# A change to a kernel

A Trainium2 kernel in raw Bass. Each change is traced through the code before it is run; then its result is given, and at the end why.

## The inputs

From the reference program:

~~~python
D_MODEL = 1024
BATCH = 1
SEQ = 512
DEPTH = 2
N_A = DEPTH // 2
N_B = DEPTH - N_A
N_HEADS = 16
HEAD_DIM = D_MODEL // N_HEADS
CONV_W = 31
FFN_DIM = 2816
FFN_CONV_W = 3
PLE_DIM = 256
Q_BLOCK = 128
LN_EPS = 1e-5
DN_ALPHA = (2.0 * DEPTH) ** 0.25
DN_BETA = (8.0 * DEPTH) ** -0.25
DEPTH_2 = 1
HEAD_DIM_2 = 64
ROPE_DIM = HEAD_DIM_2 // 4
ROPE_THETA = 500000.0
DIFF_HEADS = 4
DIFF_V_DIM = 2 * HEAD_DIM_2
NSA_HEADS = 8
NSA_KV_HEADS = 2
NSA_GROUP = NSA_HEADS // NSA_KV_HEADS
N_BRANCH = 3
CMP_BLOCK = 32
CMP_STRIDE = 16
CMP_HIDDEN = 4 * HEAD_DIM_2
SEL_BLOCK = 64
SEL_TOP_N = 16
WINDOW = 512
D_FF = 2816
SEL_Q_CHUNK = 64
MIX_WIDTH = DIFF_HEADS * DIFF_V_DIM + NSA_HEADS * HEAD_DIM_2
IN_SIZES = (DIFF_HEADS * 2 * HEAD_DIM_2, DIFF_HEADS * 2 * HEAD_DIM_2, DIFF_HEADS * DIFF_V_DIM,
            NSA_HEADS * HEAD_DIM_2) + (NSA_KV_HEADS * HEAD_DIM_2,) * 6 + (NSA_HEADS * N_BRANCH,)
IN_WIDTH = sum(IN_SIZES)
EPS = 1e-6
NEG_INF = -1e30
FORCE_SCORE = 1e9
def setup_inputs(seed=0):
    out = dict(first_inputs(seed))
    for name, value in second_inputs(seed + 1).items():
        if name != "x":
            out[name + "_2"] = value
    return out
def setup_inputs(seed=0):
    import zlib
    import numpy as np
    out = dict(_drawn_inputs(seed))
    spreads = {}
    factors = {'a_pw1_b': 4.302,
     'a_ln_g': 4.801,
     'a_ln_b': 4.452,
     'ffn_conv_b': 6.452,
     'lambda_k2_2': 40.875,
     'cmp_pe_k_2': 25.554,
     'a_pw2_b': 3.458}
    for name, (base, spread) in spreads.items():
        noise = np.random.default_rng([zlib.crc32(name.encode()), seed]).standard_normal(out[name].shape)
        drawn = base * np.exp(spread * noise) if base else spread * noise
        out[name] = jnp.asarray(drawn.astype(out[name].dtype))
    for name, factor in factors.items():
        out[name] = (out[name] * factor).astype(out[name].dtype)
    return out
~~~

## The kernel

This version passes the check below. Parts that the changes do not touch are left out, as marked.

~~~python
from contextlib import ExitStack
import concourse.bass as bass
from concourse import mybir
F32 = mybir.dt.float32
F32R = mybir.dt.float32r
BF16 = mybir.dt.bfloat16
ACT = mybir.ActivationFunctionType
ALU = mybir.AluOpType
AX_X = mybir.AxisListType.X
P = 128
S = 512
D = 1024
KT = D // P
# ... lines 14 to 18 left out
DVE_TAPS = CONV_W - PE_TAPS - POOL_TAPS
FINISH_AT = 10
FCONV_W = 3
QT = S // P
# ... lines 23 to 25 left out
ALPHA = 4.0 ** 0.25
# ... lines 27 to 44 left out
CHUNK = {}
NCHUNKS = 0
for _n, _k in COUNTS:
    CHUNK[_n] = NCHUNKS
# ... lines 49 to 61 left out
ROWS = ["pw2_b", "mix_g0", "mix_b0", "ffn_g0", "ffn_b0", "mix_g1", "mix_b1", "ffn_g1", "ffn_b1", "ff1_post", "mix_post",
# ... lines 63 to 83 left out
def item_bank(i):
    if i < 2:
        return 4 + i
    return (7, 6, 0)[i % 3] if i < 10 else (6, 7)[i % 2]
# ... lines 88 to 102 left out
def build_block(nc, ws, xT, xN, pT, params, consts, rope, w1, rows, out):
    with ExitStack() as ctx:
        def sb(name, shape, dt=F32):
            return ctx.enter_context(nc.sbuf_tensor(name, shape, dt))
        def sem(name):
            return ctx.enter_context(nc.semaphore(name))
        def overlay(specs):
            with ExitStack() as sub:
                return [sub.enter_context(nc.sbuf_tensor(n, s, d)) for n, s, d in specs]
# ... lines 112 to 114 left out
        xr = sb("xr", [P, QT, D])
        xH = sb("xH", [P, KT, S], F32R)
        xL = sb("xL", [P, KT, S], F32R)
        tmp = sb("tmp", [P, 10, S])
        b_row = sb("b_row", [P, D])
        par = sb("par", [P, NPAR])
        con = sb("con", [P, NCON])
        bcon = sb("bcon", [P, 3 * P], BF16)
        tri = sb("tri", [P, 2, P], F32R)
        rstd, vturn0 = b_row[:, 0:S], b_row[:, S:D]
        st = sb("st", [P, 288])
# ... lines 126 to 132 stand in the diff
        gpad, gH, gL, diagH, diagL, prods, pool_sum, dwH, dwL = overlay([
            ("gpad", [P, 2, GP], F32), ("gH", [P, 2, GP], F32R),
# ... lines 135 to 142 left out
        _, proj, pf, pH, pL = overlay([("pgap", [P, 14848], F32), ("proj", [P, QT, D], F32), ("pf", [P, 2, S], F32),
# ... lines 144 to 153 left out
        flat = tmp[:].rearrange("p a b -> p (a b)")
        prob = flat[:, 0:2 * SCORE_COLS].rearrange("p (m c) -> p m c", m=2)
        pre = flat[:, 2560:3584].rearrange("p (a b) -> p a b", a=2)
        rot = flat[:, 3584:4096]
# ... lines 158 to 165 stand in the diff
            return par[:, bass.ds(PCOL[name] + n, w)]
        def cc(name, w=P):
            return con[:, CCOL[name]:CCOL[name] + w]
        identB, maskSB, maskCB = bcon[:, 0:P], bcon[:, P:2 * P], bcon[:, 2 * P:3 * P]
# ... lines 170 to 176 left out
        x_high = sem("x_high")
        x_ready = sem("x_ready")
# ... lines 179 to 187 left out
        block_done = sem("block_done")
        block_taken = sem("block_taken")
        row_loaded = {n: sem(f"row_{n}") for n in ROWS}
        row_halved = sem("row_halved")
        neg_mean = sem("neg_mean")
        post_sum = sem("post_sum")
# ... lines 194 to 204 stand in the diff
        glu_pad = sem("glu_pad")
        glu_banks_free = sem("glu_banks_free")
# ... lines 207 to 222 left out
        ple_added = sem("ple_added")
# ... lines 224 to 300 left out
        FULL = {n: i for i, n in enumerate(["pw2", "down0", "wo", "down1", "down2", "wout", "down3"])}
        LN_OF = {n: i for i, n in enumerate(["pw2", "down0", "wo", "down1"])}
# ... lines 303 to 309 stand in the diff
        def figure(name, q, k):
            return stat[:, FULL[name] % 2, q, k:k + 1]
        block = ctx.enter_context(nc.Block())
        def fp(ap):
            return ap.bitcast(F32)
        @block.sync
        def _(sp_e):
# ... lines 317 to 375 left out
        def _(pe):
# ... lines 377 to 387 left out
            def first_pair(b0, b1, c):
                pe.wait_ge(low_ready, c + 2)
                for k in range(KT):
                    pe.wait_ge(x_ready, XV["in"] + k + 1)
                    cols = slice(k * P, k * P + P)
                    for i, b in enumerate((b0, b1)):
                        mm = three(b, ((c + i) % SLOTS, cols), xH[:, k, :], xL[:, k, :], k == 0, k == KT - 1)
                        if k == KT - 1:
                            mm.then_inc(chunk_done, 1)
            def by_tokens(bank, slot, half, rh, rl, start, stop):
                w = slice(half * S, half * S + S)
# ... lines 399 to 425 stand in the diff
                                       xL[:, k, HALF[h]], k == 0, k == KT - 1)
                            if h == 1 and k == KT - 1:
                                mm.then_inc(chunk_done, 1)
            def full_product(name, nk, rH, rL, ready, ready_base, banks_free):
                c0 = CHUNK[name]
                def one_k(k, first=False):
                    pe.wait_ge(low_ready, c0 + k + 1)
                    pe.wait_ge(ready, ready_base + k + 1)
# ... lines 434 to 470 left out
            def ffn(inst, xname):
# ... lines 472 to 475 left out
                if inst < 2:
                    pe.wait_ge(ple_sig, 8 * inst + 6)
                    tile_product(ps[4][:], c0, c0 % SLOTS)
# ... lines 479 to 487 stand in the diff
                        pe.wait_ge(h_made, t * 2 + (24 * inst + j + 1))
                        gate_and_up(j, t * 4 + (c0 + 2 * j))
                def banks_free(n):
                    if n == 0:
                        pe.wait_ge(h_made, 24 * inst + 24)
# ... lines 493 to 502 left out
            def ple(layer, xname):
                c0 = CHUNK[f"ple{layer}"]
                full = FULL[("pw2", "wo")[layer]]
                pe.wait_ge(p_ready, layer + 1)
                pe.wait_ge(low_ready, c0 + 2)
                for q in range(2):
# ... lines 509 to 522 stand in the diff
                    for q in qs:
                        t = slice(q * P, q * P + P)
                        for half in range(2):
                            mm = by_tokens(ps[2 * q + half], c % SLOTS, half, xH[:, k, t], xL[:, k, t], k == 0, last)
                            if last and (q, half) != (QT - 1, 1):
                                mm.then_inc(gate_done, 1)
                    return mm
                pe.wait_ge(proj_kept, QT * layer + QT)
# ... lines 531 to 537 stand in the diff
                for k in range(2, KT):
                    pe.wait_ge(x_ready, XV[xname] + KT + k + 1)
# ... lines 540 to 545 left out
            def conv_taps(n):
# ... lines 547 to 550 left out
                bank = ps[4 + j][:]
# ... lines 552 to 616 left out
            def pair(p, j, more, first=False):
# ... lines 618 to 633 left out
                if not more:
                    keep_warm(7, 10)
# ... lines 636 to 643 stand in the diff
                pair(p, p % 2, p < KT - 1, first=p == 0)
            pe.wait_ge(a_ready, 6 * KT)
# ... lines 646 to 784 left out
            def weigh_pair(i):
                j, branch = (i - DIFF_HEADS) // 2, (i - DIFF_HEADS) % 2
                v, bank = (vsN, vwN)[branch], ps[sum_bank(j)]
# ... lines 788 to 799 left out
                for g in range(2):
                    r = slice(DH * g, DH * g + DH)
                    pe.matmul(bank[r, 0:P], v[:, 0, r], turned_block(g, 0, 0), start=False, stop=False,
                              skip_group_check=True)
            def weigh_compressed(j):
                pe.wait_ge(pct_ready, j // 2 + 1)
                r = slice(DH * (j % 2), DH * (j % 2) + DH)
# ... lines 807 to 813 stand in the diff
                pe.matmul(ps[3 + i], cc("swap"), kcvc[:, i, :], start=True, stop=True).then_inc(swapped, 1)
# ... lines 815 to 870 left out
        def _(act):
# ... lines 872 to 876 left out
            def high_after(c, t=0):
                act.wait_ge(chunk_done, t * SLOTS + (c + 1))
                high(c + LEAD, t)
# ... lines 880 to 921 left out
            def load_row(name, to):
                act.dma_start(to, rows[ROWS.index(name)]).then_inc(row_loaded[name], 16)
            steps = [0]
            def inverse_std(name, q, total, to, eps):
                act.activation(figure(name, q, 9), figure(name, q, total), ACT.Ln, scale=1.0 / D,
                               bias=cc("eps", 2)[:, eps:eps + 1]).then_inc(stat_step, 1)
                steps[0] += 1
                act.wait_ge(stat_step, steps[0])
                ins = act.activation(figure(name, q, to), figure(name, q, 9), ACT.Exp, scale=-0.5)
# ... lines 931 to 949 stand in the diff
                else:
                    act.wait_ge(chunk_done, CHUNK[name] + dict(COUNTS)[name])
                act.activation(squares[:], banks[:, 2 * q:2 * q + 2, :].rearrange("p a b -> p (a b)"), ACT.Square,
                               accum_out=figure(name, q, 3)).then_inc(post_sum, 1)
                act.wait_ge(post_sum, QT * FULL[name] + q + 1)
                inverse_std(name, q, 3, 4, 1)
                act.sem_inc(post_std, 1)
# ... lines 957 to 988 stand in the diff
                def keep(q):
                    if q < QT - 1:
                        act.wait_ge(proj_done, (QT - 1) * layer + q + 1)
                    else:
# ... lines 993 to 1016 stand in the diff
                        act.wait_ge(gate_done, 7 * layer + b + 1)
                    else:
                        act.wait_ge(chunk_done, c0 + KT + 2)
                    act.activation(gates[:, b // 2, (b % 2) * S:(b % 2) * S + S], ps[b], ACT.Sigmoid).then_inc(ple_sig, 1)
                high_after(c0 + KT + 1)
            def p_parts(layer):
                act.wait_ge(p_loaded, 16 * layer + 16)
                for k in range(2):
                    act.activation(pH[:, k, :], pf[:, k, :], ACT.Copy).then_inc(p_high, 1)
            def ffn(inst):
# ... lines 1027 to 1030 left out
                with act.Fori(0, FT // 2) as t:
                    for j in range(2):
                        f = t * 2 + j
                        high_after(c0 + 2 * j, t)
                        if inst < 2:
                            act.wait_ge(h_made, t * 2 + (24 * inst + j + 1))
                            act.activation(tmp[:, j, :], ps[4 + 2 * j][:], ACT.Identity,
                                           scale=pc(f"fcw{inst}", f * FCONV_W + 2), bias=pc(f"fcb{inst}", f))\
# ... lines 1039 to 1052 left out
            for n in range(KT):
# ... lines 1054 to 1069 left out
                for i in range(POOL_TAPS):
                    tap = PE_TAPS + i
                    act.activation(prods[:, i, :], gpad[:, j, tap:tap + S], ACT.Copy, scale=pc("dw_w", n * CONV_W + tap))\
                        .then_inc(prod_ready, 1)
            act.preload_act_table_set("natural_log_exp_and_others")
# ... lines 1075 to 1089 stand in the diff
                    act.activation(qT[:, j, :], ps[7][:], ACT.Copy, scale=DH ** -0.5).then_inc(qkv_copied, 1)
                elif which == 1:
                    act.activation(kT[:, j, :], ps[6][:], ACT.Copy).then_inc(qkv_copied, 1)
                else:
                    act.activation(vT[:], ps[7 if p else 5][:], ACT.Copy).then_inc(qkv_copied, 1)
# ... lines 1095 to 1142 left out
            act.sem_inc(q_free, 1)
# ... lines 1144 to 1146 left out
            for p in range(KT):
                pair(p, p % 2, p < KT - 1, first=p == 0)
# ... lines 1149 to 1173 stand in the diff
                act.activation(g_row, g_row, ACT.Copy, scale=0.5).then_inc(row_halved, 1)
            def post_and_pre(name, xname, following):
                high(CHUNK[following] + 1)
# ... lines 1177 to 1190 stand in the diff
            act.wait_ge(chunk_done, CHUNK["down2"] + FT)
            act.dma_start(ropeT[:].rearrange("p a t -> p (a t)"), rope).then_inc(rope_loaded, 16)
            for kv in range(2):
                act.dma_start(w1b[:, kv, :], w1[kv]).then_inc(w1_loaded, 16)
            c0 = CHUNK["hybrid"]
            def copy_turned_item(i):
# ... lines 1197 to 1202 left out
                else:
                    dst = {"vs": vsN[:], "vw": vwN[:], "dv": dvN[:, h % 2, :, :]}[name]
                    ins = act.activation(dst, ps[b].rearrange("p (q g) -> p q g", q=QT), ACT.Copy)
# ... lines 1206 to 1310 left out
        def _(dve):
# ... lines 1312 to 1322 left out
            def conf_norm():
# ... lines 1324 to 1327 left out
                for n in range(KT + 2):
                    if n < KT:
                        dve.tensor_tensor(tmp[:, n, :], tmp[:, n, :], rstd, ALU.mult).then_inc(normed, 1)
                    if n >= 2:
                        dve.wait_ge(affine, 2 * (n - 2) + 2)
                        dve.tensor_tensor(cL[:, n - 2, :], tmp[:, n - 2, :], fp(cH[:, n - 2, :]), ALU.subtract)\
                            .then_inc(c_ready, 1)
            def wait_block(name, q):
                if q < QT - 1:
# ... lines 1337 to 1397 stand in the diff
                    i = dve.tensor_tensor(pL[:, k, :], pf[:, k, :], fp(pH[:, k, :]), ALU.subtract)
# ... lines 1399 to 1410 stand in the diff
                dve.sem_inc(h_made, 2)
                with dve.Fori(0, FT // 2) as t:
                    for j in range(2):
                        f = t * 2 + j
                        if inst < 2:
                            dve.wait_ge(tap2, t * 2 + (FT * inst + j + 1))
# ... lines 1417 to 1433 left out
            steps = DVE_TAPS + 2
# ... lines 1435 to 1440 left out
            for n in range(KT):
# ... lines 1442 to 1449 left out
                for i in range(DVE_TAPS):
# ... lines 1451 to 1456 left out
                    if i == 0:
                        ins = dve.tensor_scalar(sums[0], g, w, pc("dw_b", n), ALU.mult, ALU.add)
                    elif i == 1:
                        ins = dve.tensor_scalar(sums[1], g, w, None, ALU.mult)
                    else:
                        dst = tmp[:, n, :] if i == DVE_TAPS - 1 else sums[i % 2]
                        ins = dve.scalar_tensor_tensor(dst, g, w, sums[i % 2], ALU.mult, ALU.add)
# ... lines 1464 to 1468 left out
                dve.wait_ge(taps, steps * n + DVE_TAPS + 1)
                dve.wait_ge(pool_added, (POOL_TAPS - 1) * (n + 1))
                dve.tensor_tensor(tmp[:, n, :], tmp[:, n, :], pool_sum[:, j, :], ALU.add).then_inc(taps, 1)
            finish_conv(KT - 1)
            conf_norm()
            ple_parts(0)
            dve.wait_ge(xN_loaded, 16)
# ... lines 1476 to 1495 stand in the diff
                    dve.scalar_tensor_tensor(lg[:, h, off:off + w], ps[3 * h + b][:, 0:w], 0.0, lg[:, h, off:off + w],
                                             ALU.max, ALU.add).then_inc(sp_ready, 1)
            def softplus_low(p, h):
                dve.wait_ge(sp_high, p * 2 + (h + 1))
                dve.tensor_tensor(spL[:, h, :], lg[:, h, :], fp(spH[:, h, :]), ALU.subtract).then_inc(sp_low, 1)
            def pair(p):
# ... lines 1502 to 1507 left out
                dve.tensor_tensor(mL[:, m, :].rearrange("p o t -> p (o t)"), ps[6][:],
                                  fp(mH[:, m, :].rearrange("p o t -> p (o t)")), ALU.subtract).then_inc(m_ready, 1)
# ... lines 1510 to 1546 stand in the diff
            dve.wait_ge(lam_steps, 1)
            dve.tensor_reduce(st[:, 128:130], st[:, 0:2 * DH].rearrange("p (a d) -> p a d", a=2), AX_X, ALU.add)\
                .then_inc(lam_steps, 1)
            hybrid0 = CHUNK["hybrid"]
# ... lines 1551 to 1564 left out
            def finish_copy(i):
                dve.wait_ge(swapped, i + 1)
                blk = (blk_k, blk_v)[i]
                for odd in range(2):
                    r = slice(DH * odd, DH * odd + DH)
                    for g in range(2):
                        src = kcvc[r, i, :] if g == odd else ps[3 + i][r, :]
                        src = src.rearrange("p (c s two) -> p s c two", s=8, two=2)
# ... lines 1573 to 1706 left out
            for i in range(DIFF_HEADS, MAPS + 1):
# ... lines 1708 to 1721 left out
                if ends:
                    n = 2 * j - 2
                    dve.wait_ge(x_high, XV["mixer"] + n + 1)
                    dve.scalar_tensor_tensor(xL[:, n, :], ps[sum_bank(j)], pc("subln"), fp(xH[:, n, :]), ALU.mult,
                                             ALU.subtract).then_inc(x_ready, 1)
                    dve.wait_ge(x_high, XV["mixer"] + n + 2)
# ... lines 1728 to 1741 stand in the diff
    def by_output(w):
        n = w.shape[1] // P
        return w.reshape(KT, P, n, P).transpose(2, 1, 0, 3).reshape(n, P, KT * P)
    def by_k(w):
        return w.reshape(w.shape[0] // P, P, D)
# ... lines 1747 to 1750 left out
    at = np.concatenate([[0], np.cumsum(sizes)])
# ... lines 1752 to 1796 left out
    row = {"pw2_b": a["a_pw2_b"][0], "ff1_post": a["ff1_norm_post_2"][0], "mix_post": a["mix_norm_post_2"][0],
           "ff2_post": a["ff2_norm_post_2"][0]}
# ... lines 1799 to 1847 left out
~~~

## The check

Each version is built for the chip and then run in the instruction-level simulator with its race detector on. The run must end, and the outputs must be finite and agree with the reference within bounds. A version can fail by a data race, a semaphore race, a deadlock, NaN or inf, wrong values, a read of memory that it has not written, or a refusal by the build. The simulator fills memory that was never written with NaN and refuses most reads of bytes that still belong to an earlier tile.

## Change 1, to the kernel above

~~~diff
--- before.py
+++ after.py
@@ -126,7 +126,7 @@
         stat = sb("stat", [P, 2, QT, 10])
         sq = [tmp[:, 8, :], tmp[:, 9, :]]
         g_row = tmp[:, 8:10, :].rearrange("p a b -> p (a b)")
-        squares, = overlay([("squares", [P, D], F32)])
+        squares, turner = overlay([("squares", [P, D], F32), ("turner", [P, QT, P], F32)])
         hH, hL = overlay([("hH", [P, FT, S], F32R), ("hL", [P, FT, S], F32R)])
         GP = CONV_W - 1 + S
         cH, cL = overlay([("cH", [P, KT, S], F32R), ("cL", [P, KT, S], F32R)])
@@ -158,8 +158,7 @@
         blk_k = flat[:, 4096:4096 + NC * CMP_BLOCK].rearrange("p (s g c) -> p s g c", s=PAIRS, g=2)
         junk = flat[:, 4096:4096 + S]
         gates = flat[:, 0:QT * D].rearrange("p (q d) -> p q d", q=QT)
-        ring = tmp[:, 0:2, :].rearrange("p a (b t) -> p (a b) t", b=2)
-        scaled_x = flat[:, 1024:4096].rearrange("p (a d) -> p a d", a=3)
+        xg = flat[:, 0:QT * D].rearrange("p (q d) -> p q d", q=QT)
         banks = ctx.enter_context(nc.psum_tensor("banks", [P, 8, 512], F32))
         ps = [banks[:, i, :] for i in range(8)]
         def pc(name, n=0, w=1):
@@ -194,11 +193,10 @@
         pre_sum = sem("pre_sum")
         stat_step = sem("stat_step")
         post_std = sem("post_std")
-        x_unit = sem("x_unit")
-        x_affine = sem("x_affine")
+        x_centred = sem("x_centred")
+        gained = sem("gained")
         x_normed = sem("x_normed")
         x_turned = sem("x_turned")
-        tile_scaled = sem("tile_scaled")
         res_step = sem("res_step")
         xN_loaded = sem("xN_loaded")
         glu_sig = sem("glu_sig")
@@ -303,7 +301,11 @@
         POST_OF = {n: i for i, n in enumerate(["down2", "wout", "down3"])}
         PRE_OF = {n: i for i, n in enumerate(["down1", "down2", "wout"])}
         TURN = {n: i for i, n in enumerate(["mix0", "ffn0", "mix1", "ff1_pre", "mix_pre", "ff2_pre"])}
-        RES_STEPS = [QT, 3 * QT, 5 * QT, 7 * QT]
+        RES_STEPS = [2 * QT, 3 * QT, 4 * QT, 5 * QT]
+        TURN_BANKS = {"mix0": ((4, 5, 6, 7), (4, 5, 6, 7)), "ffn0": ((0, 1, 2, 3), (4, 5, 0, 1))}
+        TURN_BANKS["mix1"] = TURN_BANKS["mix0"]
+        for n in ("ff1_pre", "mix_pre", "ff2_pre"):
+            TURN_BANKS[n] = ((0, 1, 2, 3), (6, 7, 0, 1))
         XV = {"in": 0, "mix0": KT, "ffn0": 3 * KT, "mix1": 5 * KT, "ff1_pre": 7 * KT, "mix_pre": 9 * KT,
               "mixer": 11 * KT, "ff2_pre": 12 * KT}
         HALF = [slice(0, S // 2), slice(S // 2, S)]
@@ -399,27 +401,35 @@
                 pe.matmul(bank, rh, wH[:, slot, w], start=start, stop=False)
                 pe.matmul(bank, rl, wH[:, slot, w], start=False, stop=False)
                 return pe.matmul(bank, rh, wL[:, slot, w], start=False, stop=stop)
-            def turn_half(xname, h, b0, src):
-                i = TURN[xname]
-                pe.wait_ge(x_normed, QT * i + 2 * h + 2)
-                for b in range(4):
-                    for n in (2 * b, 2 * b + 1):
-                        for q in (2 * h, 2 * h + 1):
-                            o = (n % 2) * 2 * P + (q % 2) * P
-                            mm = pe.transpose(ps[b0 + b][:, o:o + P], src(q)[:, n * P:n * P + P], cc("ident"))
-                    mm.then_inc(x_turned, 1)
-            def in_place(q):
+            def turn_block(xname, q, src):
+                h = q // 2
+                pe.wait_ge(x_normed, QT * TURN[xname] + q + 1)
+                for n in range(KT):
+                    bank = ps[TURN_BANKS[xname][h][n // 2]]
+                    o = (n % 2) * 2 * P + (q % 2) * P
+                    mm = pe.matmul(bank[:, o:o + P], src(q)[:, n * P:n * P + P], turner[:, q, :], start=True, stop=True)
+                    if q % 2 and n % 2:
+                        mm.then_inc(x_turned, 1)
+            def centred(name):
+                def src(q):
+                    pe.wait_ge(x_centred, QT * LN_OF[name] + q + 1)
+                    return xg[:, q, :]
+                return src
+            def updated(q):
                 return xr[:, q, :]
-            def in_ring(q):
-                return scaled_x[:, q % 3, :]
-            def first_chunks(outs, c, xname, src, turn_at=KT):
-                turn_half(xname, 0, 0, src)
+            def first_chunks(outs, c, name, xname, src, turn_at, fill):
+                turn_block(xname, 0, src)
+                turn_block(xname, 1, src)
                 pe.wait_ge(low_ready, c + 2)
+                pe.wait_ge(block_taken, 8 * FULL[name] + (8 if xname == "ffn0" else 6))
+                for _ in range(fill):
+                    pe.matmul(outs[0][:, 0:3 * P], identB, bcon[:], start=True, stop=True)
                 for h in range(2):
                     for k in range(KT):
-                        if KT * h + k == turn_at:
-                            pe.wait_ge(tile_scaled, 2 * KT * TURN[xname] + KT)
-                            turn_half(xname, 1, 0, src)
+                        for q in (2, 3):
+                            if KT * h + k == turn_at[q - 2]:
+                                pe.wait_ge(block_taken, 8 * FULL[name] + 8)
+                                turn_block(xname, q, src)
                         pe.wait_ge(x_ready, XV[xname] + KT * h + k + 1)
                         for i, b in enumerate(outs):
                             mm = three(b[:, HALF[h]], ((c + i) % SLOTS, slice(k * P, k * P + P)), xH[:, k, HALF[h]],
@@ -479,9 +489,10 @@
                     tile_product(ps[5][:], c0 + 1, (c0 + 1) % SLOTS)
                     pe.wait_ge(ple_sig, 8 * inst + 8)
                 else:
-                    pe.wait_ge(block_taken, 8 * FULL["down1" if inst == 2 else "wout"] + 6)
-                    first_chunks((ps[4], ps[5]), c0, xname, in_ring)
-                    pe.wait_ge(block_taken, 8 * FULL["down1" if inst == 2 else "wout"] + 8)
+                    if inst == 2:
+                        first_chunks((ps[4], ps[5]), c0, "down1", xname, updated, (6, 8), 8)
+                    else:
+                        first_chunks((ps[4], ps[5]), c0, "wout", xname, updated, (4, 8), 8)
                 gate_and_up(1, c0 + 2)
                 with pe.Fori(1, FT // 2) as t:
                     for j in range(2):
@@ -509,14 +520,17 @@
                     pe.wait_ge(block_taken, 8 * full + 2 * q + 2)
                     project_p(layer, q).then_inc(proj_done, 1)
                 pe.wait_ge(block_taken, 8 * full + 8)
-                turn_half(xname, 0, 4, in_place)
+                src = centred(("pw2", "wo")[layer])
+                turn_block(xname, 0, src)
+                turn_block(xname, 1, src)
                 for q in range(2, QT):
                     pe.wait_ge(proj_kept, QT * layer + q - 1)
                     mm = project_p(layer, q)
                     if q < QT - 1:
                         mm.then_inc(proj_done, 1)
-                pe.wait_ge(tile_scaled, 2 * KT * TURN[xname] + KT)
-                turn_half(xname, 1, 4, in_place)
+                pe.wait_ge(x_ready, XV[xname] + KT)
+                turn_block(xname, 2, src)
+                turn_block(xname, 3, src)
                 def gate(k, qs, last=False):
                     c = c0 + 2 + k
                     pe.wait_ge(low_ready, c + 1)
@@ -531,7 +545,7 @@
                 for k in range(2):
                     pe.wait_ge(x_ready, XV[xname] + k + 1)
                     gate(k, (0, 1))
-                pe.wait_ge(tile_scaled, 2 * KT * TURN[xname] + 2 * KT)
+                pe.wait_ge(x_ready, XV[xname] + 2 * KT)
                 for k in range(2):
                     pe.wait_ge(x_ready, XV[xname] + KT + k + 1)
                     gate(k, (2, 3)).then_inc(chunk_done, 1)
@@ -636,8 +650,7 @@
                 values(p, j)
                 if more:
                     turn_values(p + 1, 1 - j)
-            pe.wait_ge(block_taken, 8 * FULL["down0"] + 8)
-            first_chunks((ps[7], ps[6]), c0, "ffn0", in_place, KT // 2)
+            first_chunks((ps[7], ps[6]), c0, "down0", "ffn0", centred("down0"), (4, 6), 3)
             project(0, 0, 2)
             turn_values(0, 0)
             for p in range(KT):
@@ -807,7 +820,7 @@
                 pe.matmul(ps[sum_bank(j)], vcBD[r, :], pcT[r, j // 2, :], start=False, stop=True,
                           skip_group_check=True).then_inc(o_ready, 1)
             pe.wait_ge(block_taken, 8 * FULL["down2"] + 6)
-            first_chunks((ps[item_bank(0)], ps[item_bank(1)]), c0, "mix_pre", in_ring)
+            first_chunks((ps[item_bank(0)], ps[item_bank(1)]), c0, "down2", "mix_pre", updated, (4, 8), 8)
             project_item(2)
             for i in range(2):
                 pe.wait_ge(item_read[4 + i], 1)
@@ -931,19 +944,18 @@
                 ins.then_inc(stat_step, 1)
                 steps[0] += 1
                 act.wait_ge(stat_step, steps[0])
-            def unit_block(name, q, ready):
-                i = QT * LN_OF[name] + q + 1
-                act.wait_ge(neg_mean, i)
+            def turning_matrix(name, q, std):
+                act.activation(turner[:, q, :], cc("ident"), ACT.Copy, scale=figure(name, q, std)).then_inc(x_normed, 1)
+            def deviation(name, q):
+                act.wait_ge(neg_mean, QT * LN_OF[name] + q + 1)
                 act.activation(squares[:], xr[:, q, :], ACT.Square, bias=figure(name, q, 2),
                                accum_out=figure(name, q, 3)).then_inc(post_sum, 1)
                 act.wait_ge(post_sum, QT * FULL[name] + q + 1)
                 inverse_std(name, q, 3, 4, 0)
-                act.activation(figure(name, q, 5), figure(name, q, 4), ACT.Copy, scale=figure(name, q, 2))\
-                    .then_inc(stat_step, 1)
-                steps[0] += 1
-                act.wait_ge(stat_step, steps[0])
-                act.activation(xr[:, q, :], xr[:, q, :], ACT.Identity, scale=figure(name, q, 4),
-                               bias=figure(name, q, 5)).then_inc(ready, 1)
+                act.sem_inc(post_std, 1)
+            def unit_block(name, q):
+                deviation(name, q)
+                turning_matrix(name, q, 4)
             def post_block(name, q):
                 if q < QT - 1:
                     act.wait_ge(block_done, (QT - 1) * FULL[name] + q + 1)
@@ -957,32 +969,33 @@
             def pre_block(name, xname, q):
                 i = PRE_OF[name]
                 if name == "down1":
-                    act.wait_ge(x_affine, q + 1)
+                    act.wait_ge(res_step, RES_STEPS[2] + q + 1)
                 else:
                     act.wait_ge(block_taken, 8 * FULL[name] + 2 * q + 2)
-                if q == QT - 1:
-                    act.wait_ge(x_turned, 8 * TURN[xname] + 4)
-                act.activation(scaled_x[:, q % 3, :], xr[:, q, :], ACT.Square, accum_out=figure(name, q, 6))\
-                    .then_inc(pre_sum, 1)
+                act.activation(squares[:], xr[:, q, :], ACT.Square, accum_out=figure(name, q, 6)).then_inc(pre_sum, 1)
                 act.wait_ge(pre_sum, QT * i + q + 1)
                 inverse_std(name, q, 6, 7, 1)
-                act.activation(scaled_x[:, q % 3, :], xr[:, q, :], ACT.Copy, scale=figure(name, q, 7))\
-                    .then_inc(x_normed, 1)
-            def high_half(xname, h, at=None):
-                for n in range(KT):
-                    if n == 5 and at:
-                        at()
-                    i = KT * h + n
-                    act.wait_ge(tile_scaled, 2 * KT * TURN[xname] + i + 1)
-                    act.activation(xH[:, n, HALF[h]], ring[:, i % 4, :], ACT.Copy).then_inc(x_high, 1)
-            def layer_norm(name, xname, following):
+                turning_matrix(name, q, 7)
+            def high_tiles(xname, h, lo, hi, shift=None, gain=None):
+                for b in range(lo, hi):
+                    act.wait_ge(x_turned, 8 * TURN[xname] + 4 * h + b + 1)
+                    bank = ps[TURN_BANKS[xname][h][b]]
+                    for n in (2 * b, 2 * b + 1):
+                        if shift:
+                            ins = act.activation(xH[:, n, HALF[h]], bank[:, HALF[n % 2]], ACT.Identity, bias=pc(shift, n))
+                        else:
+                            ins = act.activation(xH[:, n, HALF[h]], bank[:, HALF[n % 2]], ACT.Copy, scale=pc(gain, n))
+                        ins.then_inc(x_high, 1)
+            def layer_norm(name, xname, shift, following):
                 c = CHUNK[following]
                 high(c + 1)
-                for q in range(QT):
-                    unit_block(name, q, x_normed)
+                for q in range(3):
+                    unit_block(name, q)
+                high_tiles(xname, 0, 0, 3, shift=shift)
+                unit_block(name, 3)
+                high_tiles(xname, 0, 3, 4, shift=shift)
                 high_after(c - 1)
-                high_half(xname, 0)
-                high_half(xname, 1)
+                high_tiles(xname, 1, 0, 4, shift=shift)
             def mix_norm(layer):
                 name, xname = ("pw2", "wo")[layer], f"mix{layer}"
                 c0 = CHUNK[f"ple{layer}"]
@@ -993,24 +1006,27 @@
                         act.wait_ge(chunk_done, c0 + 2)
                     act.activation(proj[:, q, :], banks[:, 2 * (q % 2):2 * (q % 2) + 2, :].rearrange("p a b -> p (a b)"),
                                    ACT.Copy).then_inc(proj_kept, 1)
+                if layer == 0:
+                    act.wait_ge(res_step, QT)
+                load_row(f"mix_b{layer}", b_row[:])
                 high(c0 + 1)
                 for q in range(QT):
-                    unit_block(name, q, x_normed)
+                    unit_block(name, q)
                 high_after(c0 - 1)
                 keep(0)
+                high_tiles(xname, 0, 0, 2, shift=f"mix_b{layer}")
+                keep(1)
                 high(c0 + LEAD)
-                keep(1)
-                high_half(xname, 0, lambda: keep(2))
+                high_tiles(xname, 0, 2, 4, shift=f"mix_b{layer}")
+                keep(2)
                 keep(3)
-                high_half(xname, 1)
+                high_tiles(xname, 1, 0, 4, shift=f"mix_b{layer}")
             def ple(layer):
                 c0 = CHUNK[f"ple{layer}"]
-                act.wait_ge(res_step, RES_STEPS[2 * layer])
-                load_row(f"mix_g{layer}", g_row)
-                load_row(f"mix_b{layer}", b_row[:])
                 for i in range(1, KT + 1):
                     high_after(c0 + i)
                 act.preload_act_table(ACT.Sigmoid)
+                act.wait_ge(res_step, RES_STEPS[2 * layer])
                 act.wait_ge(x_ready, XV[f"mix{layer}"] + 2 * KT)
                 for b in range(8):
                     if b < 7:
@@ -1075,15 +1091,16 @@
             conf_norm()
             act.wait_ge(normed, KT)
             load_row("pw2_b", b_row[:])
+            load_row("mix_g0", g_row)
             p_parts(0)
             highs("pw2")
             mix_norm(0)
             ple(0)
-            act.wait_ge(res_step, RES_STEPS[1])
+            act.wait_ge(res_step, RES_STEPS[0])
             load_row("ffn_g0", g_row)
             load_row("ffn_b0", b_row[:])
             ffn(0)
-            layer_norm("down0", "ffn0", "qkv")
+            layer_norm("down0", "ffn0", "ffn_b0", "qkv")
             def copy_qkv(p, j, which):
                 act.wait_ge(chunk_done, CHUNK["qkv"] + 3 * p + which + 1)
                 if which == 0:
@@ -1149,25 +1166,29 @@
             act.wait_ge(m_ready, KT)
             load_p(1)
             p_parts(1)
+            act.wait_ge(res_step, RES_STEPS[1])
+            load_row("mix_g1", g_row)
             highs("wo")
             mix_norm(1)
             ple(1)
-            act.wait_ge(res_step, RES_STEPS[3])
+            act.wait_ge(res_step, RES_STEPS[2])
             load_row("ffn_g1", g_row)
             load_row("ffn_b1", b_row[:])
             ffn(1)
             high(CHUNK["gateup2"] + 1)
-            unit_block("down1", 0, x_unit)
-            unit_block("down1", 1, x_unit)
+            deviation("down1", 0)
+            deviation("down1", 1)
             pre_block("down1", "ff1_pre", 0)
             pre_block("down1", "ff1_pre", 1)
-            unit_block("down1", 2, x_unit)
-            high_after(CHUNK["gateup2"] - 1)
-            unit_block("down1", 3, x_unit)
-            high_half("ff1_pre", 0)
+            deviation("down1", 2)
+            high_tiles("ff1_pre", 0, 0, 2, gain="ff1_pre")
+            deviation("down1", 3)
+            high_tiles("ff1_pre", 0, 2, 4, gain="ff1_pre")
             pre_block("down1", "ff1_pre", 2)
             pre_block("down1", "ff1_pre", 3)
-            high_half("ff1_pre", 1)
+            high_after(CHUNK["gateup2"] - 1)
+            high_tiles("ff1_pre", 1, 0, 4, gain="ff1_pre")
+            act.wait_ge(res_step, RES_STEPS[3])
             load_row("ff1_post", g_row)
             def halve_row(name):
                 act.wait_ge(row_loaded[name], 16)
@@ -1177,14 +1198,15 @@
                 post_block(name, 0)
                 post_block(name, 1)
                 pre_block(name, xname, 0)
+                post_block(name, 2)
                 pre_block(name, xname, 1)
-                post_block(name, 2)
                 post_block(name, 3)
+                high_tiles(xname, 0, 0, 2, gain=xname)
+                pre_block(name, xname, 2)
+                high_tiles(xname, 0, 2, 4, gain=xname)
+                pre_block(name, xname, 3)
                 high_after(CHUNK[following] - 1)
-                high_half(xname, 0)
-                pre_block(name, xname, 2)
-                pre_block(name, xname, 3)
-                high_half(xname, 1)
+                high_tiles(xname, 1, 0, 4, gain=xname)
             halve_row("ff1_post")
             ffn(2)
             post_and_pre("down2", "mix_pre", "hybrid")
@@ -1337,61 +1359,43 @@
                     dve.wait_ge(block_done, (QT - 1) * FULL[name] + q + 1)
                 else:
                     dve.wait_ge(chunk_done, CHUNK[name] + dict(COUNTS)[name])
-            def add_block(name, q):
+            def add_block(name, q, factor=1.0):
                 wait_block(name, q)
                 for half in range(2):
                     w = slice(half * S, half * S + S)
-                    dve.scalar_tensor_tensor(xr[:, q, w], ps[2 * q + half], 1.0, xr[:, q, w], ALU.mult, ALU.add,
+                    dve.scalar_tensor_tensor(xr[:, q, w], xr[:, q, w], factor, ps[2 * q + half], ALU.mult, ALU.add,
                                              accum_out=figure(name, q, half)).then_inc(block_taken, 1)
                 dve.wait_ge(block_taken, 8 * FULL[name] + 2 * q + 2)
                 dve.tensor_scalar(figure(name, q, 2), figure(name, q, 0), figure(name, q, 1), -1.0 / D, ALU.add, ALU.mult)\
                     .then_inc(neg_mean, 1)
-            def update_block(name, row, q):
-                dve.wait_ge(post_std, QT * POST_OF[name] + q + 1)
+            def centre_block(name, q):
+                dve.wait_ge(neg_mean, QT * LN_OF[name] + q + 1)
+                dve.scalar_tensor_tensor(xg[:, q, :], xr[:, q, :], figure(name, q, 2), g_row, ALU.add, ALU.mult)\
+                    .then_inc(x_centred, 1)
+            def finish_block(name, q):
+                dve.wait_ge(post_std, QT * FULL[name] + q + 1)
+                dve.wait_ge(x_centred, QT * LN_OF[name] + q + 1)
+                dve.scalar_tensor_tensor(xr[:, q, :], xg[:, q, :], figure(name, q, 4), b_row[:], ALU.mult, ALU.add)\
+                    .then_inc(res_step, 1)
+            def update_block(name, q):
+                dve.wait_ge(post_sum, QT * FULL[name] + q + 1)
                 for half in range(2):
                     w = slice(half * S, half * S + S)
-                    dve.scalar_tensor_tensor(ps[2 * q + half], ps[2 * q + half], figure(name, q, 4), g_row[:, w], ALU.mult,
-                                             ALU.mult).then_inc(x_affine, 1)
+                    dve.tensor_tensor(ps[2 * q + half], ps[2 * q + half], g_row[:, w], ALU.mult).then_inc(gained, 1)
+                dve.wait_ge(post_std, QT * FULL[name] + q + 1)
                 for half in range(2):
                     w = slice(half * S, half * S + S)
-                    dve.wait_ge(x_affine, QT + 8 * POST_OF[name] + 2 * q + half + 1)
-                    dve.tensor_tensor(xr[:, q, w], ps[2 * q + half], xr[:, q, w], ALU.add).then_inc(block_taken, 1)
-            def scale_half(name, xname, h, b0, g, b=None):
-                i0 = KT * h
-                t0 = 2 * KT * TURN[xname]
-                for n in range(KT + 2):
-                    if n < KT:
-                        i = i0 + n
-                        dve.wait_ge(x_turned, 8 * TURN[xname] + 4 * h + n // 2 + 1)
-                        if i >= 4:
-                            dve.wait_ge(x_ready, XV[xname] + i - 3)
-                        src = ps[b0 + n // 2][:, HALF[n % 2]]
-                        if b:
-                            ins = dve.tensor_scalar(ring[:, i % 4, :], src, pc(g, n), pc(b, n), ALU.mult, ALU.add)
-                        else:
-                            ins = dve.tensor_scalar(ring[:, i % 4, :], src, pc(g, n), None, ALU.mult)
-                        ins.then_inc(tile_scaled, 1)
-                    if n >= 2:
-                        m = n - 2
-                        i = i0 + m
-                        if i == 6:
-                            dve.wait_ge(post_sum, QT * FULL[name] + QT)
-                        dve.wait_ge(x_high, XV[xname] + i + 1)
-                        dve.tensor_tensor(xL[:, m, HALF[h]], ring[:, i % 4, :], fp(xH[:, m, HALF[h]]), ALU.subtract)\
+                    dve.wait_ge(gained, 8 * POST_OF[name] + 2 * q + half + 1)
+                    dve.scalar_tensor_tensor(xr[:, q, w], ps[2 * q + half], figure(name, q, 4), xr[:, q, w], ALU.mult,
+                                             ALU.add).then_inc(block_taken, 1)
+            def low_tiles(xname, h, lo, hi, shift=None, gain=None):
+                for b in range(lo, hi):
+                    dve.wait_ge(x_high, XV[xname] + KT * h + 2 * b + 2)
+                    bank = ps[TURN_BANKS[xname][h][b]]
+                    for n in (2 * b, 2 * b + 1):
+                        dve.scalar_tensor_tensor(xL[:, n, HALF[h]], bank[:, HALF[n % 2]], pc(shift or gain, n),
+                                                 fp(xH[:, n, HALF[h]]), ALU.add if shift else ALU.mult, ALU.subtract)\
                             .then_inc(x_ready, 1)
-            res = [0]
-            def residual(g, b):
-                dve.wait_ge(row_loaded[g], 16)
-                dve.wait_ge(row_loaded[b], 16)
-                for q in range(QT):
-                    dve.scalar_tensor_tensor(xr[:, q, :], xr[:, q, :], ALPHA, g_row, ALU.mult, ALU.mult).then_inc(res_step, 1)
-                res[0] += QT
-                for q in range(QT):
-                    dve.wait_ge(res_step, res[0] - QT + q + 1)
-                    dve.scalar_tensor_tensor(xr[:, q, :], b_row[:], ALPHA, xr[:, q, :], ALU.mult, ALU.add)\
-                        .then_inc(res_step, 1)
-                res[0] += QT
-                dve.wait_ge(res_step, res[0])
             def ple_parts(layer):
                 for k in range(2):
                     dve.wait_ge(p_high, 2 * layer + k + 1)
@@ -1399,12 +1403,14 @@
                     if k == 1:
                         i.then_inc(p_ready, 1)
             def ple(layer):
+                dve.wait_ge(res_step, RES_STEPS[2 * layer])
                 for q in range(QT):
                     dve.wait_ge(ple_sig, 8 * layer + 2 * q + 2)
                     dve.wait_ge(proj_kept, QT * layer + q + 1)
                     dve.tensor_tensor(gates[:, q, :], gates[:, q, :], proj[:, q, :], ALU.mult).then_inc(ple_step, 1)
                     dve.wait_ge(ple_step, QT * layer + q + 1)
-                    dve.tensor_tensor(xr[:, q, :], xr[:, q, :], gates[:, q, :], ALU.add).then_inc(ple_added, 1)
+                    dve.scalar_tensor_tensor(xr[:, q, :], xr[:, q, :], ALPHA, gates[:, q, :], ALU.mult, ALU.add)\
+                        .then_inc(ple_added, 1)
                 dve.wait_ge(ple_added, QT * layer + QT)
             def ffn(inst):
                 c0 = CHUNK[f"gateup{inst}"]
@@ -1476,20 +1482,30 @@
             dve.wait_ge(row_loaded["pw2_b"], 16)
             for q in range(QT):
                 dve.scalar_tensor_tensor(xr[:, q, :], xr[:, q, :], ALPHA, b_row[:], ALU.mult, ALU.add).then_inc(res_step, 1)
-            res[0] += QT
-            dve.wait_ge(res_step, res[0])
+            dve.wait_ge(res_step, QT)
+            dve.wait_ge(row_loaded["mix_g0"], 16)
             for q in range(QT):
                 add_block("pw2", q)
-            scale_half("pw2", "mix0", 0, 4, "mix_g0", "mix_b0")
-            scale_half("pw2", "mix0", 1, 4, "mix_g0", "mix_b0")
-            residual("mix_g0", "mix_b0")
+                centre_block("pw2", q)
+            for h in range(2):
+                low_tiles("mix0", h, 0, 4, shift="mix_b0")
+            dve.wait_ge(row_loaded["mix_b0"], 16)
+            for q in range(QT):
+                finish_block("pw2", q)
             ple(0)
             ffn(0)
+            dve.wait_ge(row_loaded["ffn_g0"], 16)
+            dve.wait_ge(row_loaded["ffn_b0"], 16)
             for q in range(QT):
                 add_block("down0", q)
-            scale_half("down0", "ffn0", 0, 0, "ffn_g0", "ffn_b0")
-            scale_half("down0", "ffn0", 1, 0, "ffn_g0", "ffn_b0")
-            residual("ffn_g0", "ffn_b0")
+                if q < 3:
+                    centre_block("down0", q)
+            low_tiles("ffn0", 0, 0, 2, shift="ffn_b0")
+            centre_block("down0", 3)
+            low_tiles("ffn0", 0, 2, 4, shift="ffn_b0")
+            low_tiles("ffn0", 1, 0, 4, shift="ffn_b0")
+            for q in range(QT):
+                finish_block("down0", q)
             def softplus(p, h):
                 dve.wait_ge(ln_ready, p * 2 + (h + 1))
                 for b, off, w in BANKS3:
@@ -1510,37 +1526,44 @@
             with dve.Fori(0, KT) as p:
                 pair(p)
             ple_parts(1)
+            dve.wait_ge(res_step, RES_STEPS[1])
+            dve.wait_ge(row_loaded["mix_g1"], 16)
             for q in range(QT):
-                add_block("wo", q)
-            scale_half("wo", "mix1", 0, 4, "mix_g1", "mix_b1")
-            scale_half("wo", "mix1", 1, 4, "mix_g1", "mix_b1")
-            residual("mix_g1", "mix_b1")
+                add_block("wo", q, ALPHA)
+                centre_block("wo", q)
+            for h in range(2):
+                low_tiles("mix1", h, 0, 4, shift="mix_b1")
+            dve.wait_ge(row_loaded["mix_b1"], 16)
+            for q in range(QT):
+                finish_block("wo", q)
             ple(1)
             ffn(1)
-            def affine_block(q):
-                dve.wait_ge(x_unit, q + 1)
-                dve.tensor_tensor(xr[:, q, :], xr[:, q, :], g_row, ALU.mult).then_inc(res_step, 1)
-                res[0] += 1
-                dve.wait_ge(res_step, res[0])
-                dve.tensor_tensor(xr[:, q, :], xr[:, q, :], b_row[:], ALU.add).then_inc(x_affine, 1)
             dve.wait_ge(row_loaded["ffn_g1"], 16)
             dve.wait_ge(row_loaded["ffn_b1"], 16)
             add_block("down1", 0)
+            centre_block("down1", 0)
             add_block("down1", 1)
-            affine_block(0)
-            affine_block(1)
+            finish_block("down1", 0)
+            centre_block("down1", 1)
+            finish_block("down1", 1)
             add_block("down1", 2)
+            centre_block("down1", 2)
             add_block("down1", 3)
-            affine_block(2)
-            scale_half("down1", "ff1_pre", 0, 0, "ff1_pre")
-            affine_block(3)
-            scale_half("down1", "ff1_pre", 1, 0, "ff1_pre")
+            low_tiles("ff1_pre", 0, 0, 2, gain="ff1_pre")
+            finish_block("down1", 2)
+            centre_block("down1", 3)
+            low_tiles("ff1_pre", 0, 2, 4, gain="ff1_pre")
+            finish_block("down1", 3)
+            low_tiles("ff1_pre", 1, 0, 4, gain="ff1_pre")
+            dve.wait_ge(res_step, RES_STEPS[3])
             ffn(2)
             dve.wait_ge(row_halved, 1)
-            for q in range(QT):
-                update_block("down2", "ff1_post", q)
-            scale_half("down2", "mix_pre", 0, 0, "mix_pre")
-            scale_half("down2", "mix_pre", 1, 0, "mix_pre")
+            for q in range(3):
+                update_block("down2", q)
+            low_tiles("mix_pre", 0, 0, 2, gain="mix_pre")
+            update_block("down2", 3)
+            low_tiles("mix_pre", 0, 2, 4, gain="mix_pre")
+            low_tiles("mix_pre", 1, 0, 4, gain="mix_pre")
             lam = pc("lams", 0, 4 * DH).rearrange("p (a b d) -> p a b d", a=2, b=2)
             dve.tensor_tensor(st[:, 0:2 * DH].rearrange("p (a d) -> p a d", a=2), lam[:, :, 0, :], lam[:, :, 1, :],
                               ALU.mult).then_inc(lam_steps, 1)
@@ -1728,14 +1751,16 @@
                     dve.tensor_tensor(xL[:, n + 1, :], ps[sum_bank(j - 1)], fp(xH[:, n + 1, :]), ALU.subtract)\
                         .then_inc(x_ready, 1)
             dve.wait_ge(row_loaded["mix_post"], 16)
-            for q in range(QT):
-                update_block("wout", "mix_post", q)
-            scale_half("wout", "ff2_pre", 0, 0, "ff2_pre")
-            scale_half("wout", "ff2_pre", 1, 0, "ff2_pre")
+            for q in range(3):
+                update_block("wout", q)
+            low_tiles("ff2_pre", 0, 0, 2, gain="ff2_pre")
+            update_block("wout", 3)
+            low_tiles("ff2_pre", 0, 2, 4, gain="ff2_pre")
+            low_tiles("ff2_pre", 1, 0, 4, gain="ff2_pre")
             ffn(3)
             dve.wait_ge(row_halved, 2)
             for q in range(QT):
-                update_block("down3", "ff2_post", q)
+                update_block("down3", q)
 def lay_out(inputs):
     import numpy as np
     a = {k: np.asarray(v) for k, v in inputs.items()}
~~~

### Trace

1. The diff, in order.
- Memory: `turner` [P, QT, P] sits after `squares`; `xg` covers tmp rows 0 to 7; `ring` and `scaled_x` go.
- Semaphores: `x_centred` and `gained` come; `x_unit`, `x_affine` and `tile_scaled` go. `RES_STEPS` becomes [8, 12, 16, 20]. `TURN_BANKS` is new.
- PE: `turn_half` becomes `turn_block`, a matmul against `turner[:, q]`, one call per token block. `first_chunks` waits for `block_taken` after its first two turns and adds filler matmuls. The old waits before the calls for ffn inst 2 and 3 and for `down0` are removed; the `mix_pre` one stays.
- PE `ple`: sources become `centred`, and waits move from `tile_scaled` to `x_ready`.
- ACT: `deviation`, `turning_matrix` and `high_tiles` appear; the row loads move.
- DVE: `centre_block`, `finish_block` and `low_tiles` appear; ALPHA moves into `ple` and `add_block("wo", q, ALPHA)`.

2. Arithmetic of the turn. The Trainium skill's TensorE page gives `lhsT.T @ rhs`. With lhsT a [token, feature] block and rhs a diagonal of standard-deviation inverses, the output is [feature, token], scaled per token. For `mix0`, `xg` is (x + neg_mean) * g, and `high_tiles` adds `pc("mix_b0", n)`. That is the layer norm. `low_tiles` forms (bank + b) - xH. The pre-norm path uses `updated(q)`, figure 7 and a gain. Operands are SBUF fp32 with PSUM fp32 output, legal here.

3. ALPHA. Old `residual` scaled xr and the shift. Now `finish_block("pw2")` leaves xr unscaled, `ple(0)` computes ALPHA*xr + gates, and `down0` adds with factor 1. `wo` uses ALPHA after `down0`. `ple(1)` uses ALPHA, and `down1` uses 1. Each norm output that needs it is scaled once.

4. Is `res_step` consistent? The initial pw2_b pass gives 4, finish pw2 gives 8, finish down0 gives 12, finish wo gives 16, finish down1 gives 20. These match `RES_STEPS`. ACT waits 8 before `ffn_g0`, 12 before `mix_g1`, 16 before `ffn_g1` and 20 before `ff1_post`. The `mix_b0` load waits for `QT`, after pw2_b is read.

5. `post_std` now counts QT*FULL+q+1. `deviation` increments it for pw2, down0, wo and down1 (16 in all), so down2 starts at 17, equal to QT*4+1. `deviation` waits for `stat_step` before its `sem_inc`, so figure 4 has landed. `post_block` keeps its own increment.

6. `xg` against `gates`: `gates` shares bytes 0 to 16383 of tmp. ACT waits `RES_STEPS[2 * layer]` before the sigmoids, after every `finish_block` read of `xg`, and that read follows the turns through `x_turned` and `x_high`. This closes.

7. `turner` occupies bytes 4096 to 6143 of the overlay, tile 2 of hH or cH. Its first write for a norm follows block 0's completion. How many k tiles the product's tail reads per block is in left-out lines, so nothing is concluded from it.

8. Banks of `mix0`: before its turns PE has `pe.wait_ge(block_taken, 8 * full + 8)`, so banks 4 to 7 have been read. The second half reuses banks 4 to 7 after `x_ready` reaches XV+8, which is all the `low_tiles` reads of half 0. This closes.

9. Second-half turns in `first_chunks`: with turn_at (4, 8), q=2 goes to banks 6, 7, 0, 1 after `x_ready` at XV+4 (tiles 0 to 3, banks 0 and 1) and `block_taken` +8. Block 3's banks 6 and 7 are free by then. For ffn0, q=2 uses 4, 5, 0, 1 under the same two waits. Outputs 7 and 6 stay separate. This closes.

10. First-half turns: may q=0 write banks that still hold block 1? For q=0, n runs 0 to 7 over `TURN_BANKS[...][0]` = 0, 1, 2, 3. Block 1's sums are in `ps[2 * q + half]`, banks 2 and 3. The n=4 matmul writes bank 2. The order must come from the waits above it.

11. Case down1: ACT issues `deviation("down1", 0)`, `deviation("down1", 1)`, then `pre_block` 0. The second deviation waits for neg_mean of block 1, which follows `block_taken` +4. So x_normed 13 implies banks 2 and 3 were read. This case is ordered.

12. Case mix_pre: `pe.wait_ge(block_taken, 8 * FULL["down2"] + 6)` still stands before `first_chunks`. Blocks 0 to 2 are done. Ordered.

13. Case down0, with FULL 1, LN_OF 1 and TURN 1. PE waits `x_normed` >= 5 and, in `centred`, `x_centred` >= 5. x_normed 5 comes from `unit_block("down0", 0)`, which waits neg_mean 5 only. x_centred 5 comes from DVE's `centre_block("down0", 0)`. DVE issues `add_block("down0", 1)` after that, and it reads ps[2] and ps[3]. Neither increment follows those reads. The removed line was `pe.wait_ge(block_taken, 8 * FULL["down0"] + 8)`; its replacement in `first_chunks` stands after both `turn_block` calls. So the n=4 matmul of q=0 has no wait covering DVE's read of bank 2.

14. Case wout: ACT does post 0, post 1, pre 0. `pre_block` 0 waits `block_taken` at 8*FULL+2, block 0 only. `update_block("wout", 1)` reads and writes banks 2 and 3 in place and is not covered. The +6 wait formerly before `first_chunks` is gone here. The same hole appears.

15. Can queue order hide it? PE finishing all blocks of down0 before the turn orders PE with itself, but gives no increment from DVE for block 1. The left-out part of `full_product` might hold one, but no printed line does. The PSUM page says two engines on one bank and quadrant at once collide, and that bank accesses need semaphore guards.

16. Deadlock check: for down0, DVE adds and centres 0 to 2, adds 3, then low-tiles. PE needs blocks 0 and 1 normed and then `block_taken` +8, which precede the low tiles. ACT's q=3 unit follows its first high tiles, which need only the half-0 turns. No cycle appears.

17. Forecast: the arithmetic and counts close. What stays open is the PE write into banks 2 and 3 at `down0`, met first, and at `wout`, against DVE's access to block 1. A data race is the likely first failure; the remaining doubt is an unseen wait in the product's tail.

Verdict before the run: it fails with a data race (chance of passing: 27 in 100).

### Result

The version failed with a data race.

~~~text
PsumBankConflict: PSUM bank conflict (core 0): PE WRITE(banks) and the earlier DVE READ(banks) both use PSUM bank 2, partitions 0-31, and nothing orders them: the earlier instruction is DVE instruction #346 and engine PE is only synchronized with DVE instructions through #345.
Prior Instruction I-11729 : DVE TensorScalarPtr wait:S[block_done]>=5 out=[dt.float32@xr_set+1024:[[4096, 128], [1, 512]], dt.float32@stat_set+50:[[80, 128], [1, 1]]] in=[dt.float32@xr_set+1024:[[4096, 128], [1, 512]], 1, dt.float32@banks_set+1024:[[4096, 128], [1, 512]]] op0=AluOpType.mult reverse0=False op1=AluOpType.add reverse1=False apply_transpose=False is_tensor_scalar_addr=False is_scalar_tensor_tensor=True is_tensor_tensor_scan=False negate_second_output=False  update:S[block_taken]++1
Current Instruction I-2368 :  PE Matmult wait:S[x_centred]>=5 out=[dt.float32@banks_set+1024:[[4096, 128], [1, 128]]] in=[dt.float32@turner_set:[[512, 128], [1, 128]], dt.float32@tmp_set+512:[[5120, 128], [1, 128]]] start_tensor_calc=True stop_tensor_calc=True tile_size=(128, 128) tile_position=(0, 0) 
~~~

## Trying a fix

Steps 13 and 14 already found this. PE's write at `banks_set+1024`, bank 2, waits only `x_centred` >= 5, while DVE #346 is the first half of `add_block("down0", 1)`, shown by `block_done` >= 5. A wait at 8 * FULL[name] + 4 before the turns also covers `wout`.

~~~diff
--- before.py
+++ after.py
@@ -419,4 +419,5 @@
                 return xr[:, q, :]
             def first_chunks(outs, c, name, xname, src, turn_at, fill):
+                pe.wait_ge(block_taken, 8 * FULL[name] + 4)
                 turn_block(xname, 0, src)
                 turn_block(xname, 1, src)
~~~

Each block adds 2 to `block_taken`, in DVE order, so +4 means that banks 0 to 3 were last read or written by `add_block` or `update_block` before the first turns. Both of those blocks finish before any low tile, so no cycle forms; `down1` and `mix_pre` were already covered. The remaining risk is a fault hidden behind this one, perhaps from `turner` over live bytes or the early row loads, whose neighbours are partly left out. Chance of passing: 77 in 100.

The patched version passed the check.

The run confirms that the wait at `+ 4` orders the turns after DVE's adds from banks 0 to 3 (at `wout`, after its updates in place); the patched version was not run on a chip. It cures the fault. It gives up an overlap: tiles 0 to 3 of block 0 go to banks 0 and 1 and could start before block 1 is added. The same line serves `wout`, which no run tested alone. No other printed place needs the wait.

## Why change 1 failed

The Trainium skill's PSUM page gives the rule: two engines on one bank and quadrant need a semaphore between them, by bank and not by address. Before the change, the `+ 8` wait protected `down0` and a `+ 6` wait protected `wout`, each ahead of the first turn.

A chip could be harmed too, since nothing holds PE back from bank 2 while DVE reads it. The page has a PE write against a VectorE read raising `PSUM_COLLISION`, and PE could overwrite the down0 sums before they are added (not run).

The trace in hindsight. The forecast was right, and step 13 decided it. Step 15 left open a possible wait in the unprinted tail of `full_product`; the result settles that none ordered this read. Step 14's hole at `wout` was never run to a message; it holds by the printed lines, and the patched version closes it, since its added wait is in `first_chunks`. Step 7 left the `turner` overlap open on left-out lines; the failure says nothing of it, but the simulator passed the patched version.

To carry over. When a turn is split from two token blocks to one block at a time, list every PSUM bank that the first piece writes and check that its waits cover the earlier reads and writes of all those banks by other engines, not only those for the block it consumes.
